# Four-layer trunk mixing attention, short convolution, conformer convolution and gated FFNs

A Trainium2 kernel in Tile, and a series of changes to it. Each change is traced through the code, then its result is given.

The kernel runs four layers over 256 tokens, each a mixer (attention, short convolution, conformer or attention again) followed by a gated feed-forward block, with the residual held in the `h2` tiles. `Stream` loads packed weight blocks by DMA into three raw buffers and splits each piece into a rounded part on ScalarE and a remainder on VectorE, and `mm3` multiplies with three TensorE matmuls per chunk. Weight pieces are consumed strictly in the order that `plan` yields, so every `st.take()` must match that order. In attention, the generators in `work` interleave the softmax work of finished head pairs with the projections through `step`. SBUF tags (`act`, `tmp`, `tiny`) and PSUM tags (`A`, `B`, `S`) rotate fixed slots, and Tile adds the semaphores between writers and readers.

## The inputs

The reference program's inputs, by name, type and shape:

~~~text
x: float32 [1, 256, 1024]
positions: int32 [1, 256]
mix_norm_pre: float32 [4, 1024]
mix_norm_post: float32 [4, 1024]
ffn_norm_pre: float32 [4, 1024]
ffn_norm_post: float32 [4, 1024]
attn_w_qkv: float32 [2, 1024, 9216]
attn_w_o: float32 [2, 1024, 1024]
sc_w_in: float32 [1, 1024, 3072]
sc_w_conv: float32 [1, 3, 1024]
sc_w_out: float32 [1, 1024, 1024]
cc_w_pw1: float32 [1, 1024, 2048]
cc_b_pw1: float32 [1, 2048]
cc_w_dw: float32 [1, 31, 1024]
cc_b_dw: float32 [1, 1024]
cc_ln_g: float32 [1, 1024]
cc_ln_b: float32 [1, 1024]
cc_w_pw2: float32 [1, 1024, 1024]
cc_b_pw2: float32 [1, 1024]
ffn_w_in: float32 [4, 1024, 5632]
ffn_w_conv: float32 [4, 3, 5632]
ffn_w_out: float32 [4, 2816, 1024]
~~~

## The kernel

This version passes the check below.

~~~python
import math
from contextlib import ExitStack
import numpy as np
import concourse.bass as bass
import concourse.tile as tile
from concourse import mybir
from concourse._compat import with_exitstack
F32 = mybir.dt.float32
F32R = mybir.dt.float32r
I32 = mybir.dt.int32
AF = mybir.ActivationFunctionType
ALU = mybir.AluOpType
P = 128
D = 1024
T = 256
DEPTH = 4
KD = D // P
F = 2816
KF = F // P
NH = 16
DH = 64
NQ = 4
ROT = DH // 4
THETA = 500000.0
CONV = 31
EPS_RMS = 1e-6
EPS_LN = 1e-5
BIG = 1e30
HKF = KF // 2
SLOTS = 11
NACT = 32
PE_TAPS = (13, 13, 13, 13)
SPLIT = 60
EVERY = 3
LAG = 8
NCST = 2 * P + ROT // 2
PCOLS = {}
def _col(name, n):
    PCOLS[name] = sum(v[1] for v in PCOLS.values()), n
for _l in range(DEPTH):
    for _n in ("mpre", "mpost", "fpre", "fpost"):
        _col(f"{_n}{_l}", KD)
    for _j in range(3):
        _col(f"fconv{_l}_{_j}", 2 * KF)
for _j in range(3):
    _col(f"sconv{_j}", KD)
for _j in range(CONV):
    _col(f"dw{_j}", KD)
_col("bpw1", 2 * KD)
_col("bdw", KD)
_col("lng", KD)
_col("lnb", KD)
_col("bpw2", KD)
NPAR = sum(v[1] for v in PCOLS.values())
def plan():
    nt = 3 * NH * DH
    for l in range(DEPTH):
        kind, j = l % 3, l // 3
        if kind == 0:
            for quad in range(NQ):
                for what, g in QUAD:
                    if what == "v":
                        for k0 in (0, 4):
                            yield "attn_w_qkv", j, k0, 4, 2 * nt + (g * NH + 4 * quad) * DH, 2 * P
                    else:
                        c = (g * NH + 4 * quad + 2 * (what == "b")) * DH
                        yield "attn_w_qkv", j, 0, KD, c, P
                        yield "attn_w_qkv", j, 0, KD, nt + c, P
            for d in range(KD):
                yield "attn_w_o", j, 0, KD, d * P, P
        elif kind == 1:
            for step in sc_steps():
                if step[0] == "col":
                    for c in (D, 2 * D, 0):
                        yield "sc_w_in", j, 0, KD, c + step[1] * P, P
                elif step[0] == "slab":
                    yield "sc_w_out", j, step[1], 1, 0, D
                elif step[1] % 2 == 0:
                    yield "sc_w_out", j, SC_HEAD, KD - SC_HEAD, step[1] * P, 2 * P
        else:
            for k in range(KD):
                yield "cc_w_pw1", j, 0, KD, k * P, P
                yield "cc_w_pw1", j, 0, KD, D + k * P, P
            for d in range(KD):
                yield "cc_w_pw2", j, 0, KD, d * P, P
        for step in ffn_steps():
            if step[0] == "col":
                for c in (0, F):
                    yield "ffn_w_in", l, 0, KD, c + step[1] * P, P
            elif step[0] == "slab":
                yield "ffn_w_out", l, step[1], 1, 0, D
            else:
                yield "ffn_w_out", l, FF_HEAD, KF - FF_HEAD, step[1] * P, P
QUAD = (("a", 0), ("a", 1), ("v", 0), ("a", 2), ("v", 1), ("b", 0), ("v", 2), ("b", 1), ("b", 2))
FF_HEAD = KF - 8
SC_HEAD = KD - 4
def steps(n, head, held, start):
    s = 0
    for i in range(n):
        yield "col", i
        for _ in range(3):
            if i >= start and s <= i - 3 and s < head - held:
                yield "slab", s
                s += 1
    while s < head:
        yield "slab", s
        s += 1
    for d in range(KD):
        yield "tail", d
def ffn_steps():
    return steps(KF, FF_HEAD, 4, 6)
def sc_steps():
    return steps(KD, SC_HEAD, 2, 5)
class Stream:
    def __init__(self, nc, raw_pool, w_pool, slots, ahead, blocks):
        self.nc = nc
        self.raw_pool, self.w_pool = raw_pool, w_pool
        self.slots, self.ahead = slots, ahead
        self.blocks = blocks
        self.pieces = []
        self.loaded = 0
        self.copied = 0
        self.prepped = 0
        self.used = 0
        self.held = 0
        self.raw, self.parts = {}, {}
    def add(self, n, room):
        if not self.pieces or self.pieces[-1][0] < 0:
            start = 0
        else:
            b, c, m = self.pieces[-1]
            start = b * room + c // P + m
        b, c = divmod(start, room)
        assert c + n <= room
        self.pieces.append((b, c * P, n))
    def load(self, upto, between=None):
        while self.loaded < min(upto, len(self.blocks)):
            b = self.loaded
            t = self.raw_pool.tile([P, 2 * KD * P], F32, tag="raw", name="raw")
            if between:
                self.nc.sync.dma_start(out=t[:, :KD * P], in_=self.blocks[b][:, :KD * P])
                between()
                self.nc.sync.dma_start(out=t[:, KD * P:], in_=self.blocks[b][:, KD * P:])
            else:
                self.nc.sync.dma_start(out=t, in_=self.blocks[b])
            self.raw[b] = t
            self.loaded += 1
    def first(self):
        b, c, n = self.pieces[self.copied]
        self.load(b + self.ahead)
        hi = self.w_pool.tile([P, KD * P], F32R, tag="whi", name="whi")[:, :n * P]
        lo = self.w_pool.tile([P, KD * P], F32R, tag="wlo", name="wlo")[:, :n * P]
        raw = self.raw[b][:, c:c + n * P]
        self.nc.scalar.copy(out=hi, in_=raw)
        self.parts[self.copied] = hi, lo, raw
        self.copied += 1
    def second(self):
        hi, lo, raw = self.parts[self.prepped]
        self.nc.vector.tensor_tensor(out=lo, in0=raw, in1=hi.bitcast(F32), op=ALU.subtract)
        self.prepped += 1
    def copy(self, margin=1):
        if self.copied < min(len(self.pieces), self.used - self.held + self.slots - margin):
            self.first()
    def diff(self):
        if self.prepped < self.copied:
            self.second()
    def pump(self, most=2, margin=1):
        for _ in range(most):
            if self.copied < min(len(self.pieces), self.used - self.held + self.slots - margin):
                self.first()
            if self.prepped < self.copied - 1:
                self.second()
    def take(self, cols=P):
        if self.copied <= self.used:
            self.first()
        if self.prepped <= self.used:
            self.second()
        hi, lo, _ = self.parts.pop(self.used)
        n = self.pieces[self.used][2]
        self.used += 1
        return (hi.rearrange("p (k c) -> p k c", c=cols), lo.rearrange("p (k c) -> p k c", c=cols), n * P // cols)
@with_exitstack
def trunk_kernel(ctx: ExitStack, tc: tile.TileContext, xT, pos, params, consts, masks, w8, out):
    nc = tc.nc
    cp = ctx.enter_context(tc.tile_pool(name="cp", bufs=1))
    rawp = ctx.enter_context(tc.tile_pool(name="rawp", bufs=3))
    wp = ctx.enter_context(tc.tile_pool(name="wp", bufs=SLOTS))
    ap = ctx.enter_context(tc.tile_pool(name="ap", bufs=1))
    ps = ctx.enter_context(tc.tile_pool(name="ps", bufs=1, space=bass.MemoryType.PSUM))
    st = Stream(nc, rawp, wp, SLOTS, 3, [w8[i] for i in range(w8.shape[0])])
    for _, _, _, nk, _, cols in plan():
        st.add(nk * cols // P, 2 * KD)
    par = cp.tile([P, NPAR], F32, name="par")
    cst = cp.tile([P, NCST], F32, name="cst")
    ident = cst[:, 0:P]
    ones = cst[:, P:2 * P]
    freq = cst[:, 2 * P:NCST]
    msk = cp.tile([P, 2, 512], F32, name="msk")
    h2 = [cp.tile([P, 2, T], F32, name=f"h{k}") for k in range(KD // 2)]
    h = [h2[k // 2][:, k % 2, :] for k in range(KD)]
    ctab = cp.tile([P, 2, T], F32, name="ctab")
    stab = cp.tile([P, 2, T], F32, name="stab")
    bg = cp.tile([P, KD], F32, name="bg")
    def pc(name, k):
        o, n = PCOLS[name]
        return par[:, o + k:o + k + 1]
    counter = [0]
    def act(dt=F32, tag="act", bufs=NACT, shape=(P, 2, T)):
        counter[0] += 1
        return ap.tile(list(shape), dt, tag=tag, name=f"{tag}{counter[0]}", bufs=bufs)
    def two():
        t = act(F32R)
        return t[:, 0, :], t[:, 1, :]
    def tmp():
        return act(F32, "tmp", 9, (P, T))
    def tiny(n=2):
        return act(F32, "tiny", 16, (P, n))
    def psum(tag="A"):
        counter[0] += 1
        return ps.tile([P, 512], F32, tag=tag, name=f"ps{tag}{counter[0]}", bufs={"A": 4, "B": 3, "S": 1}[tag])
    def mm3(o, whi, wlo, x, first, last):
        nc.tensor.matmul(o, lhsT=whi, rhs=x[0], start=first, stop=False)
        nc.tensor.matmul(o, lhsT=whi, rhs=x[1], start=False, stop=False)
        nc.tensor.matmul(o, lhsT=wlo, rhs=x[0], start=False, stop=last)
    def TT(out, a, b, op):
        nc.vector.tensor_tensor(out=out, in0=a, in1=b, op=op)
    def STT(out, a, s, b, op0, op1):
        nc.vector.scalar_tensor_tensor(out=out, in0=a, scalar=s, in1=b, op0=op0, op1=op1)
    def scaled(out, a, s, b=0.0):
        nc.scalar.activation(out=out, in_=a, func=AF.Identity, scale=s, bias=b)
    def perm(a):
        return a.rearrange("p (i j) -> p j i", j=4)
    def unperm(a):
        return a.rearrange("p (j i) -> p i j", j=4)
    def rstd_of(accs, eps):
        ms = psum("S")
        for i, acc in enumerate(accs):
            for c in range(2):
                nc.tensor.matmul(ms[:, c:c + 1], lhsT=acc[:, c * P:(c + 1) * P], rhs=ones[:, 0:1],
                                 start=i == 0 and c == 0, stop=i == len(accs) - 1, skip_group_check=True)
        v, y, u, r = tiny(), tiny(), tiny(), tiny()
        nc.scalar.activation(out=y, in_=ms[:, 0:2], func=AF.Sqrt, bias=epss[eps])
        nc.vector.tensor_scalar(out=v, in0=ms[:, 0:2], scalar1=eps, scalar2=-0.5, op0=ALU.add, op1=ALU.mult)
        nc.vector.reciprocal(out=y, in_=y)
        for c in range(2):
            STT(u[:, c:c + 1], y[:, c:c + 1], y[:, c:c + 1], v[:, c:c + 1], ALU.mult, ALU.mult)
        STT(r, u, 1.5, y, ALU.add, ALU.mult)
        return r
    def spread(r):
        rb = psum("S")[:, :T]
        for c in range(2):
            nc.tensor.matmul(rb[:, c * P:(c + 1) * P], lhsT=r[:, c:c + 1].to_broadcast([P, P]), rhs=ident,
                             start=True, stop=True)
        return rb
    def warm(n):
        o = psum("B")[:, :T]
        for _ in range(n):
            nc.tensor.matmul(o, lhsT=ident, rhs=cst[:, :T], start=True, stop=True)
    def spread_later(r):
        rb = act()[:, 0, :]
        return rb, lambda: nc.scalar.copy(out=rb, in_=spread(r))
    epss = {}
    for eps in (EPS_RMS, EPS_LN):
        epss[eps] = cp.tile([P, 1], F32, name=f"eps{len(epss)}")
        nc.vector.memset(epss[eps], eps)
    def bc2(a):
        return a.rearrange("p (s t) -> p s t", s=1).to_broadcast([P, 2, T])
    def boundary(mg, rb, gain, permuted=False):
        xs = [None] * KD
        def hi(k):
            x = two()
            src = perm(h[k]) if permuted else h[k]
            v = [a.rearrange("p (j i) -> p j i", j=4) for a in x] if permuted else x
            scaled(v[0], src, pc(gain, k))
            xs[k] = x, v, src
        def lo(k):
            x, v, src = xs[k]
            STT(v[1], src, pc(gain, k), v[0].bitcast(F32), ALU.mult, ALU.subtract)
            xs[k] = x
        sq = []
        def square(q):
            s = act()
            if permuted:
                for e in range(2):
                    nc.scalar.activation(out=s[:, e, :].rearrange("p (j i) -> p j i", j=4), in_=perm(h[2 * q + e]),
                                         func=AF.Square)
            else:
                nc.scalar.activation(out=s, in_=h2[q], func=AF.Square)
            sq.append(s)
        NP = KD // 2
        if mg is None:
            for q in range(NP):
                for k in (2 * q, 2 * q + 1):
                    hi(k)
                if q == 0:
                    st.copy()
                for k in (2 * q, 2 * q + 1):
                    lo(k)
                if q == 0:
                    st.diff()
            for q in range(NP):
                st.copy()
                square(q)
                st.diff()
            st.copy()
            st.diff()
        elif not gain:
            for q in range(NP):
                TT(mg[q], mg[q], bc2(rb), ALU.mult)
                if q:
                    TT(h2[q - 1], h2[q - 1], mg[q - 1], ALU.add)
                    nc.sync.dma_start(out=out[q - 1], in_=h2[q - 1])
            TT(h2[NP - 1], h2[NP - 1], mg[NP - 1], ALU.add)
            nc.sync.dma_start(out=out[NP - 1], in_=h2[NP - 1])
        else:
            for e in range(2):
                TT(mg[0][:, e, :], mg[0][:, e, :], rb, ALU.mult)
            for e in range(2):
                TT(h[e], h[e], mg[0][:, e, :], ALU.add)
                hi(e)
            for q in range(1, NP):
                TT(mg[q], mg[q], bc2(rb), ALU.mult)
                lo(2 * q - 2)
                lo(2 * q - 1)
                TT(h2[q], h2[q], mg[q], ALU.add)
                hi(2 * q)
                hi(2 * q + 1)
                square(q - 1)
            lo(KD - 2)
            lo(KD - 1)
            square(NP - 1)
        if not gain:
            return None, None
        a = sq[0]
        for s in sq[1:]:
            TT(a, a, s, ALU.add)
        acc = tmp()
        TT(acc, a[:, 0, :], a[:, 1, :], ALU.add)
        return xs, acc
    def split(x, src):
        nc.scalar.copy(out=x[0], in_=src)
        TT(x[1], src, x[0].bitcast(F32), ALU.subtract)
    def ramp(xs, os):
        ws = [st.take() for _ in os]
        alone = [i == 0 or os[i - 1].tensor is not o.tensor for i, o in enumerate(os)]
        def second(k):
            for o, (whi, wlo, _) in zip(os, ws):
                nc.tensor.matmul(o, lhsT=whi[:, k, :], rhs=xs[k][1], start=False, stop=k == KD - 1,
                                 skip_group_check=True)
        for k in range(KD):
            for o, (whi, wlo, _), a in zip(os, ws, alone):
                nc.tensor.matmul(o, lhsT=whi[:, k, :], rhs=xs[k][0], start=k == 0 and a, stop=False,
                                 skip_group_check=True)
                nc.tensor.matmul(o, lhsT=wlo[:, k, :], rhs=xs[k][0], start=False, stop=False,
                                 skip_group_check=True)
            if k:
                second(k - 1)
        second(KD - 1)
        return os
    def start_norm(xs, acc, os):
        ramp(xs, os)
        return rstd_of([acc], EPS_RMS)
    def between():
        st.diff()
        st.copy()
    def halves(t):
        return [t[:, e * T:(e + 1) * T] for e in range(2)]
    def column(xs, o, hook=None):
        whi, wlo, n = st.take()
        for k in range(n):
            if hook and k == 3:
                hook()
            mm3(o, whi[:, k, :], wlo[:, k, :], xs[k], k == 0, k == n - 1)
        return o
    class Out:
        def __init__(self, gain, permuted=False, bias=None):
            nc.scalar.preload_act_table(AF.Sqrt)
            self.gain, self.permuted, self.bias = gain, permuted, bias
            self.mg = [None] * (KD // 2)
            self.acc = []
            self.n = 0
        def evac(self, d, o):
            if self.mg[d // 2] is None:
                self.mg[d // 2] = act()
            m, s = self.mg[d // 2][:, d % 2, :], tmp()
            mv, ov, sv = m, o, s[:]
            if self.permuted:
                mv = m.rearrange("p (i j) -> p i j", j=4)
                ov = unperm(o)
                sv = sv.rearrange("p (i j) -> p i j", j=4)
            if self.bias is None:
                nc.scalar.activation(out=sv, in_=ov, func=AF.Square)
                scaled(mv, ov, pc(self.gain, d))
            else:
                nc.scalar.activation(out=sv, in_=ov, func=AF.Square, bias=pc(self.bias, d))
                scaled(mv, ov, pc(self.gain, d), bg[:, d:d + 1])
            self.acc.append(s)
            self.n += 1
            if len(self.acc) == 2 and self.n < KD:
                TT(s, s, self.acc.pop(0), ALU.add)
        def end(self):
            r = rstd_of(self.acc, EPS_RMS)
            warm(2)
            rb = spread(r)
            warm(4)
            return self.mg, rb
    class Slabs:
        def __init__(self):
            self.banks = None
        def at(self, d):
            return self.banks[d % 4][:, (d // 4) * T:(d // 4 + 1) * T]
        def mm(self, d, w, x, first=False, last=False):
            o = self.at(d)
            for i, (a, b) in enumerate(((w[0], x[0]), (w[0], x[1]), (w[1], x[0]))):
                nc.tensor.matmul(o, lhsT=a, rhs=b, start=first and i == 0, stop=last and i == 2,
                                 skip_group_check=True)
        def add(self, x):
            first = self.banks is None
            if first:
                self.banks = [psum("A") for _ in range(KD // 2)]
            whi, wlo, _ = st.take()
            for d in range(KD):
                self.mm(d, (whi[:, d, :], wlo[:, d, :]), x, first and d < 4)
        def tail(self, d, xs):
            e = KD // len(xs)
            if d % e == 0:
                self.w = st.take(e * P)
            whi, wlo, n = self.w
            cols = slice((d % e) * P, (d % e + 1) * P)
            for k in range(n):
                self.mm(d, (whi[:, k, cols], wlo[:, k, cols]), xs[k], False, k == n - 1)
            return self.at(d)
    def taps3(srcs, names, ks, between=None):
        ts = [tmp() for _ in srcs]
        for t, src, k in zip(ts, srcs, ks):
            scaled(t, src, pc(names + "2", k))
        if between:
            between()
        for j, sh in (("1", 1), ("0", 2)):
            for t, src, k in zip(ts, srcs, ks):
                STT(t[:, sh:T], src[:, 0:T - sh], pc(names + j, k), t[:, sh:T], ALU.mult, ALU.add)
        return ts
    def ffn(l, mg, rb):
        xs, acc = boundary(mg, rb, f"fpre{l}")
        gs = []
        pend = []
        def gate(last=False):
            ts = pend.pop(0)
            TT(ts[1], ts[0], ts[1], ALU.mult)
            x = two()
            nc.scalar.copy(out=x[0], in_=ts[1])
            st.diff()
            TT(x[1], ts[1], x[0].bitcast(F32), ALU.subtract)
            st.copy()
            gs.append(x)
        def evac(bank, f):
            u = act()
            TT(u, bank[:].rearrange("p (s t) -> p s t", s=2), bc2(rb), ALU.mult)
            ts = taps3([u[:, e, :] for e in range(2)], f"fconv{l}_", (f, KF + f), between)
            nc.scalar.activation(out=ts[0], in_=ts[0], func=AF.Silu)
            pend.append(ts)
            if len(pend) > 1:
                gate()
            if f == KF - 1:
                gate()
        banks = [psum("A") for _ in range(4)] + [psum("B") for _ in range(3)]
        rb, scale = spread_later(start_norm(xs, acc, halves(banks[0]) + halves(banks[1])))
        nc.scalar.preload_act_table(AF.Silu)
        slabs, out_ = Slabs(), None
        for what, i in ffn_steps():
            if what == "col":
                if i > 1:
                    bank = banks[i] if i < 7 else psum("B")
                    for o in halves(bank):
                        column(xs, o, scale)
                        if scale:
                            for f in range(2):
                                evac(banks[f], f)
                        scale = None
                    evac(bank, i)
                    between()
            elif what == "slab":
                slabs.add(gs[i])
                between()
            else:
                if out_ is None:
                    out_ = Out(f"fpost{l}")
                o = slabs.tail(i, gs[FF_HEAD:])
                out_.evac(i, o)
                if out_.n < KD - 1:
                    st.pump(2)
        return out_.end()
    def short_conv(l, mg, rb):
        xs, acc = boundary(mg, rb, f"mpre{l}")
        banks = [psum(a) for a in "AAAABB"]
        os = halves(banks[0]) + [banks[1][:, :T], banks[2][:, :T]]
        rb, scale = spread_later(start_norm(xs, acc, os))
        rb2 = act()[:, 0, :]
        os.append(column(xs, banks[2][:, T:], scale))
        nc.scalar.activation(out=rb2, in_=rb, func=AF.Square)
        os.append(column(xs, banks[3][:, :T]))
        ys = []
        slabs, out_ = Slabs(), None
        for what, k in sc_steps():
            if what == "col":
                if k > 1:
                    o1, o2 = banks[4:6] if k == 2 else (psum("B"), psum("B"))
                    os = halves(o1) + [o2[:, :T]]
                    for o in os:
                        column(xs, o)
                c, hh, b = os[:3]
                os = os[3:]
                t, y = tmp(), tmp()
                nc.scalar.copy(out=t, in_=c)
                TT(t, hh, t, ALU.mult)
                TT(t, t, rb2, ALU.mult)
                u, = taps3([t], "sconv", [k], between)
                TT(y, b, rb, ALU.mult)
                TT(y, y, u, ALU.mult)
                x = two()
                nc.scalar.copy(out=x[0], in_=y)
                between()
                TT(x[1], y, x[0].bitcast(F32), ALU.subtract)
                between()
                ys.append(x)
            elif what == "slab":
                slabs.add(ys[k])
                between()
            else:
                if out_ is None:
                    out_ = Out(f"mpost{l}")
                o = slabs.tail(k, ys[SC_HEAD:])
                out_.evac(k, o)
                if out_.n < 4:
                    st.pump(1)
        return out_.end()
    def conformer(l, mg, rb):
        xs, acc = boundary(mg, rb, f"mpre{l}")
        NP = KD // 2
        banks = [[psum("A") for _ in range(2)] for _ in range(2)]
        rb, scale = spread_later(start_norm(xs, acc, halves(banks[0][0]) + halves(banks[0][1])))
        nc.scalar.preload_act_table(AF.Sigmoid)
        us, ts, os = [None] * NP, [None] * NP, [None] * NP
        def cols(q, hook=None):
            if q > 1:
                banks[q % 2] = [psum("A") for _ in range(2)]
            for bank in banks[q % 2]:
                for o in halves(bank):
                    column(xs, o, hook)
                    hook = None
        def glu(q):
            vs = [halves(bank) for bank in banks[q % 2]]
            ss = [tmp(), tmp()]
            ts[q] = [act()[:].rearrange("p s t -> p (s t)")[:, 0:32 + T] for _ in range(2)]
            us[q] = act()
            for t in ts[q]:
                nc.gpsimd.memset(t[:, 0:32], 0.0)
            for e in range(2):
                TT(ss[e], vs[e][1], rb, ALU.mult)
                nc.scalar.activation(out=ss[e], in_=ss[e], func=AF.Sigmoid, bias=pc("bpw1", KD + 2 * q + e))
            for e in range(2):
                TT(ts[q][e][:, 32:], vs[e][0], rb, ALU.mult)
            for e in range(2):
                STT(ts[q][e][:, 32:], ts[q][e][:, 32:], pc("bpw1", 2 * q + e), ss[e], ALU.add, ALU.mult)
                scaled(us[q][:, e, :], ts[q][e][:, 32:], pc(f"dw{CONV - 1}", 2 * q + e), pc("bdw", 2 * q + e))
        def taps(q, some):
            for i, j in enumerate(some):
                sh = CONV - 1 - j
                if i % EVERY == 0:
                    between()
                for e in range(2):
                    u = us[q][:, e, sh:T]
                    STT(u, ts[q][e][:, 32:32 + T - sh], pc(f"dw{j}", 2 * q + e), u, ALU.mult, ALU.add)
        def products(q, some):
            if os[q] is None:
                os[q] = [psum("B"), psum("B")]
            for j in some:
                dg = tmp()
                sh = CONV - 1 - j
                for e in range(2):
                    w = dg[:, e * P:(e + 1) * P]
                    scaled(w, ident, pc(f"dw{j}", 2 * q + e))
                    nc.tensor.matmul(os[q][e][:, :T], lhsT=w, rhs=ts[q][e][:, 32 - sh:32 - sh + T],
                                     start=j == mine[q][0], stop=j == mine[q][-1])
        def add(q):
            for e in range(2):
                TT(us[q][:, e, :], os[q][e][:, :T], us[q][:, e, :], ALU.add)
        def mean(xs, o, q):
            for e in range(2):
                nc.tensor.matmul(o, lhsT=ones, rhs=xs[:, e, :], start=q == 0 and e == 0, stop=q == NP - 1 and e == 1)
        mine = [list(range(CONV - 1 - n, CONV - 1)) for n in PE_TAPS]
        rest = [list(range(CONV - 1 - n)) for n in PE_TAPS]
        cols(1, scale)
        glu(0)
        for q in range(NP):
            cut = len(rest[q]) * SPLIT // 100
            taps(q, rest[q][:cut])
            products(q, mine[q][:8])
            if q + 1 < NP:
                glu(q + 1)
            products(q, mine[q][8:])
            if q + 2 < NP:
                cols(q + 2)
            taps(q, rest[q][cut:])
            add(q)
        nc.scalar.preload_act_table(AF.Sqrt)
        mu = psum("S")[:, :T]
        for q in range(NP):
            mean(us[q], mu, q)
        sq = []
        for q in range(NP):
            TT(us[q], us[q], bc2(mu), ALU.subtract)
            sq.append(act())
            nc.scalar.activation(out=sq[q], in_=us[q], func=AF.Square)
        for q in (1, 2):
            TT(sq[0], sq[0], sq[q], ALU.add)
        warm(8)
        r = rstd_of([s[:, e, :] for s in (sq[0], sq[3]) for e in range(2)], EPS_LN)
        warm(2)
        rb = spread(r)
        warm(4)
        nc.scalar.preload_act_table(AF.Silu)
        ys = []
        for q in range(NP):
            TT(us[q], us[q], bc2(rb), ALU.mult)
            for e in range(2):
                k = 2 * q + e
                u = us[q][:, e, :]
                nc.scalar.activation(out=u, in_=u, func=AF.Silu, scale=pc("lng", k), bias=pc("lnb", k))
                x = two()
                nc.scalar.copy(out=x[0], in_=u)
                ys.append(x)
            if q:
                for k in (2 * q - 2, 2 * q - 1):
                    TT(ys[k][1], us[q - 1][:, k % 2, :], ys[k][0].bitcast(F32), ALU.subtract)
        for k in (KD - 2, KD - 1):
            TT(ys[k][1], us[-1][:, k % 2, :], ys[k][0].bitcast(F32), ALU.subtract)
        out_ = Out(f"mpost{l}", bias="bpw2")
        for d, o in enumerate(ramp(ys, [psum("A")[:, :T] for _ in range(4)])):
            out_.evac(d, o)
            st.pump(2)
        for d in range(4, KD):
            o = column(ys, psum("B")[:, :T])
            out_.evac(d, o)
            if out_.n < KD - 1:
                st.pump(2)
        return out_.end()
    SWAP = [(i + 8) % 16 if i < 16 else i for i in range(32)]
    def attention(l, mg, rb):
        sines, turned = rotary() if l == 0 else (None, None)
        xs, acc = boundary(mg, rb, f"mpre{l}", True)
        if l == 0:
            sines()
        ct, sn = act(), act()
        work = []
        qk = {}
        vs = {}
        ys = [None] * (NH // 2)
        first = [psum("A") for _ in range(2)]
        os4 = halves(first[0]) + halves(first[1])
        rt = []
        if l == 0:
            for o in os4:
                column(xs, o)
        else:
            rt.append(start_norm(xs, acc, os4))
            nc.scalar.preload_act_table(AF.Exp)
        def scale():
            rb = spread(rt[0])
            TT(ct, ctab, bc2(rb), ALU.mult)
            TT(sn, stab, bc2(rb), ALU.mult)
        later = []
        def rope(o, key):
            ov = o.rearrange("p (s t) -> p s t", s=2)
            sh, t = act(), act()
            def one():
                nc.vector.stream_shuffle(out=sh, in_=ov, mask=SWAP)
                TT(t, ov, ct, ALU.mult)
            def two_():
                TT(sh, sh, sn, ALU.mult)
                TT(t, t, sh, ALU.add)
            later.extend([one, two_])
            qk[key] = t
        def fill():
            if later:
                later.pop(0)()
            else:
                st.pump(1)
        def before():
            rt.append(rstd_of([acc], EPS_RMS))
            turned()
            nc.scalar.preload_act_table(AF.Exp)
        def ropes():
            scale()
            for a in waiting:
                rope(*a)
            while later and l > 0:
                later.pop(0)()
        def value(quad, g, hook=None):
            ws = [st.take(2 * P) for _ in range(2)]
            o = psum("A")
            at = (1, 0) if l == 0 else (0, 2)
            for c in range(2):
                if c:
                    fill()
                    step()
                oc = o[:, c * T:(c + 1) * T]
                for k in range(KD):
                    if hook and (c, k) == at:
                        hook()
                    whi, wlo, n = ws[k // 4]
                    xh, xl = [x[:, c * P:(c + 1) * P] for x in xs[k]]
                    nc.tensor.matmul(oc, lhsT=xh, rhs=whi[:, k % 4, :], start=k == 0, stop=False)
                    nc.tensor.matmul(oc, lhsT=xh, rhs=wlo[:, k % 4, :], start=False, stop=False)
                    nc.tensor.matmul(oc, lhsT=xl, rhs=whi[:, k % 4, :], start=False, stop=k == KD - 1)
            v = act()
            for c in range(2):
                scaled(v[:, c, :], o[:, c * T:(c + 1) * T], rt[0][:, c:c + 1])
            vs[quad, g] = v
        def scores(pair, hp, c):
            o = psum("B")
            rows = slice(hp * DH, (hp + 1) * DH)
            cols = slice(c * P, (c + 1) * P)
            for g in range(3):
                t = qk[pair, g]
                if g == 0:
                    nc.tensor.matmul(o[:, 0:T], lhsT=t[rows, 0, cols], rhs=t[rows, 1, :], start=True, stop=True)
                else:
                    nc.tensor.matmul(o[:, (1 + g) * P:(2 + g) * P], lhsT=t[rows, 0, cols], rhs=t[rows, 1, cols],
                                     start=True, stop=True)
            s = act()[:].rearrange("p s t -> p (s t)")
            mn, sm, rl = tiny(1), tiny(1), tiny(1)
            nc.vector.tensor_tensor_reduce(out=s, in0=o, in1=msk[:, c, :], scale=1.0, scalar=3e38,
                                           op0=ALU.add, op1=ALU.min, accum_out=mn)
            nc.scalar.activation(out=s, in_=s, func=AF.Exp, scale=-1.0, bias=mn, accum_out=sm)
            fill()
            nc.vector.reciprocal(out=rl, in_=sm)
            nc.vector.tensor_scalar(out=s, in0=s, scalar1=rl, scalar2=None, op0=ALU.mult)
            return s
        def turn(s, pt, c):
            o = psum("B")
            for b in range(4):
                nc.tensor.transpose(o[:, b * P:(b + 1) * P], s[:, b * P:(b + 1) * P], ident)
            for b in range(2):
                nc.scalar.copy(out=pt[b][:, :, c * P:(c + 1) * P],
                               in_=o[:, b * T:(b + 1) * T].rearrange("p (b t) -> p b t", b=2))
        def weigh(pair, pts):
            o = psum("B")
            quad, q2 = divmod(pair, 2)
            def mm(hp, g, kc, cols, blk, first, last):
                col = (2 * q2 + hp) * DH
                nc.tensor.matmul(o[hp * DH:(hp + 1) * DH, cols], lhsT=vs[quad, g][:, kc, col:col + DH],
                                 rhs=pts[hp][blk // 2][:, blk % 2, cols], start=first, stop=last)
            for kc in range(2):
                for hp in range(2):
                    mm(hp, 0, kc, slice(0, T), kc, kc == 0, False)
            for g in (1, 2):
                for c in range(2):
                    for hp in range(2):
                        mm(hp, g, c, slice(c * P, (c + 1) * P), 1 + g, False, g == 2 and c == 1)
            ys[pair] = two()
            split(ys[pair], o[:, :T])
        def pair_work(pair):
            while later:
                later.pop(0)()
            pts = [(act(), act()) for _ in range(2)]
            todo = []
            for hp in range(2):
                for c in range(2):
                    todo.append((scores(pair, hp, c), pts[hp], c))
                    if len(todo) > 2:
                        turn(*todo.pop(0))
                    yield
            for t in todo:
                turn(*t)
                yield
            weigh(pair, pts)
            yield
        wait = [0]
        def step():
            if wait[0]:
                wait[0] -= 1
                return
            while work:
                try:
                    next(work[0])
                    return
                except StopIteration:
                    work.pop(0)
        def qk_block(key, hook=None):
            o = psum("A")
            column(xs, o[:, 0:T], hook)
            st.pump(1)
            step()
            fill()
            column(xs, o[:, T:2 * T])
            st.pump(1)
            step()
            fill()
            rope(o[:], key)
        waiting = []
        for quad in range(NQ):
            for what, g in QUAD:
                if what == "v":
                    if waiting and l == 0:
                        value(quad, g, before)
                    else:
                        value(quad, g, ropes if waiting else None)
                        waiting = []
                    st.pump(2)
                    step()
                    fill()
                    fill()
                    continue
                pair = 2 * quad + (what == "b")
                if pair == 0 and g < 2:
                    waiting.append((first[g][:], (0, g)))
                else:
                    qk_block((pair, g), ropes if waiting else None)
                    waiting = []
                if g == 2:
                    work.append(pair_work(pair))
                    wait[0] = LAG if pair == 0 else 0
        ws = [st.take() for _ in range(4)]
        st.held = 4
        os = [psum("A")[:, :T] for _ in range(4)]
        for k in range(KD):
            while work and (ys[k] is None or k < KD - 1):
                step()
                st.pump(1)
                if ys[k] is not None:
                    break
            for o, (whi, wlo, _) in zip(os, ws):
                mm3(o, whi[:, k, :], wlo[:, k, :], ys[k], k == 0, k == KD - 1)
        st.held = 0
        out_ = Out(f"mpost{l}", permuted=True)
        for d, o in enumerate(os):
            out_.evac(d, o)
            st.pump(2)
        for d in range(4, KD):
            o = column(ys, psum("B")[:, :T])
            out_.evac(d, o)
            if out_.n < KD - 1:
                st.pump(2)
        return out_.end()
    def rotary():
        nf = ROT // 2
        pf, ang, kf, a2 = tmp()[:, :2], tmp()[:, :2 * nf], tmp()[:, :2 * nf], tmp()[:, :2 * nf]
        tabs = [act()[:, :, :P] for _ in range(2)]
        for t, v in zip(tabs, (1.0, 0.0)):
            nc.gpsimd.memset(t, v)
        magic = 1.5 * 2.0 ** 23
        two_pi = 2.0 * math.pi
        def TS(out, a, s1, op0, s2=None, op1=None):
            nc.gpsimd.tensor_scalar(out=out, in0=a, scalar1=s1, scalar2=s2, op0=op0, **({} if op1 is None else {"op1": op1}))
        nc.gpsimd.tensor_copy(out=pf, in_=pi_)
        for c in range(2):
            TS(ang[:, c * nf:(c + 1) * nf], freq, pf[:, c:c + 1], ALU.mult)
        for e in (20, 10, 0):
            period = two_pi * 2.0 ** e
            parts, rest = [], period
            for _ in range(3):
                q = 2.0 ** (math.floor(math.log2(abs(rest))) - 12)
                c = round(rest / q) * q
                parts.append(c)
                rest -= c
            parts.append(float(np.float32(rest)))
            TS(kf, ang, float(np.float32(1.0 / period)), ALU.mult)
            TS(kf, kf, magic, ALU.add)
            TS(kf, kf, -magic, ALU.add)
            for c in parts:
                TS(a2, kf, -c, ALU.mult)
                nc.gpsimd.tensor_tensor(out=ang, in0=ang, in1=a2, op=ALU.add)
        lim = float(np.nextafter(np.float32(math.pi), np.float32(0)))
        TS(ang, ang, lim, ALU.min, -lim, ALU.max)
        def sines():
            STT(a2, ang, -1.0, ang, ALU.mult, ALU.max)
            nc.vector.tensor_scalar(out=a2, in0=a2, scalar1=-1.0, scalar2=math.pi / 2, op0=ALU.mult, op1=ALU.add)
            for t, a, sign in zip(tabs, (a2, ang), (1.0, -1.0)):
                for half in range(2):
                    for r in range(2):
                        nc.scalar.activation(out=t[:, :, half * DH + r * nf:half * DH + (r + 1) * nf],
                                             in_=a.rearrange("p (c f) -> p c f", c=2), func=AF.Sin,
                                             scale=sign if r == 0 else 1.0)
            nc.scalar.preload_act_table(AF.Sqrt)
        def turned():
            o = psum("B")
            for i, t in enumerate(tabs):
                for c in range(2):
                    nc.tensor.transpose(o[:, i * T + c * P:i * T + (c + 1) * P], t[:, c, :], ident)
            for i, tab in enumerate((ctab, stab)):
                oi = o[:, i * T:(i + 1) * T]
                nc.scalar.copy(out=tab[:, 1, :], in_=oi)
                scaled(tab[:, 0, :], oi, -1.0 / math.sqrt(DH))
        return sines, turned
    with tc.manual_schedule():
        pi_ = cp.tile([P, 2], I32, name="pi")
        nc.scalar.dma_start(out=par[:, 0:KD], in_=params[:, 0:KD])
        nc.scalar.dma_start(out=pi_, in_=pos)
        nc.scalar.preload_act_table(AF.Sin)
        nc.sync.dma_start(out=h2[0], in_=xT[0])
        def rest():
            for q in range(1, KD // 2):
                nc.sync.dma_start(out=h2[q], in_=xT[q])
        st.load(1, rest)
        nc.sync.dma_start(out=cst, in_=consts)
        st.load(3)
        nc.sync.dma_start(out=msk, in_=masks)
        nc.sync.dma_start(out=par[:, KD:], in_=params[:, KD:])
        mg, rb = None, None
        for l in range(DEPTH):
            mg, rb = (attention, short_conv, conformer)[l % 3](l, mg, rb)
            if l == 0:
                o0, o1 = PCOLS["bpw2"][0], PCOLS["mpost2"][0]
                TT(bg, par[:, o0:o0 + KD], par[:, o1:o1 + KD], ALU.mult)
            mg, rb = ffn(l, mg, rb)
        boundary(mg, rb, None)
def _consts():
    c = np.zeros((P, NCST), np.float32)
    c[:, :P] = np.eye(P)
    c[:, P:2 * P] = 1.0 / D
    inv = (np.float32(THETA) ** (-np.arange(0, ROT, 2, dtype=np.float32) / np.float32(ROT))).astype(np.float32)
    c[:, 2 * P:] = inv
    p = np.arange(T)
    t = (p % 64) * 4 + p // 64
    m = np.zeros((P, 2, 512), np.float32)
    for ch in range(2):
        tq = t[ch * P:(ch + 1) * P, None]
        d0 = tq - t[None, :]
        tk = t[None, ch * P:(ch + 1) * P]
        m[:, ch, :T] = np.where((d0 >= 0) & (d0 <= 128), 0.0, BIG)
        m[:, ch, T:T + P] = np.where((tq % 4 == tk % 4) & (tk <= tq), 0.0, BIG)
        m[:, ch, T + P:] = np.where((tq % 16 == tk % 16) & (tk <= tq), 0.0, BIG)
    return c, m
def _pack(a):
    total = sum(nk * cols for _, _, _, nk, _, cols in plan())
    flat = np.empty((P, total), np.float32)
    at = 0
    for name, j, k0, nk, c, cols in plan():
        w = a[name][j, k0 * P:(k0 + nk) * P, c:c + cols]
        flat[:, at:at + nk * cols] = w.reshape(nk, P, cols).transpose(1, 0, 2).reshape(P, -1)
        at += nk * cols
    w8 = flat.reshape(P, -1, 2 * KD * P).transpose(1, 0, 2)
    par = np.zeros((P, NPAR), np.float32)
    def put(name, v):
        o, n = PCOLS[name]
        par[:, o:o + n] = np.asarray(v).reshape(n, P).T
    for l in range(DEPTH):
        put(f"mpre{l}", a["mix_norm_pre"][l])
        put(f"mpost{l}", a["mix_norm_post"][l])
        put(f"fpre{l}", a["ffn_norm_pre"][l])
        put(f"fpost{l}", a["ffn_norm_post"][l])
        for j in range(3):
            put(f"fconv{l}_{j}", a["ffn_w_conv"][l][j])
    for j in range(3):
        put(f"sconv{j}", a["sc_w_conv"][0][j])
    for j in range(CONV):
        put(f"dw{j}", a["cc_w_dw"][0][j])
    put("bpw1", a["cc_b_pw1"][0])
    put("bdw", a["cc_b_dw"][0])
    put("lng", a["cc_ln_g"][0])
    put("lnb", a["cc_ln_b"][0])
    put("bpw2", a["cc_b_pw2"][0])
    cst, msk = _consts()
    pos = np.asarray(a["positions"]).reshape(64, 4).T.reshape(2, P).T
    return {
        "xT": np.asarray(a["x"]).reshape(T, KD // 2, 2, P).transpose(1, 3, 2, 0),
        "pos": pos,
        "params": par,
        "consts": cst,
        "masks": msk,
        "w8": w8,
    }
def kernel(**inputs):
    import concourse.bacc as _bacc
    from concourse.bass_utils import run_bass_kernel_spmd as _run
    packed = _pack({k: np.asarray(v) for k, v in inputs.items()})
    nc = _bacc.Bacc("TRN2", target_bir_lowering=False, num_devices=1)
    arrays, args = {}, []
    for name, a in packed.items():
        a = np.ascontiguousarray(a)
        arrays[f"in_{name}_dram"] = a
        args.append(nc.dram_tensor(f"in_{name}_dram", a.shape, mybir.dt.from_np(a.dtype), kind="ExternalInput").ap())
    o = nc.dram_tensor("out_0_dram", (KD // 2, P, 2, T), F32, kind="ExternalOutput").ap()
    with tile.TileContext(nc) as tc:
        trunk_kernel(tc, *args, o)
    r = _run(nc, [arrays], core_ids=[0])
    got = r.results[0]["out_0_dram"]
    return got.transpose(3, 0, 2, 1).reshape(1, T, D)
~~~

## The check

Each version is built for the chip and then run in the instruction-level simulator with its race detector on. The run must end, and the outputs must be finite and agree with the reference within bounds. A version can fail by a data race (a PSUM bank conflict among them), a semaphore race, a deadlock, NaN or inf, wrong values, a read of memory that it has not written, or a refusal by the build. The simulator fills memory that was never written with NaN and refuses most reads of bytes that still belong to an earlier tile. Tile gives a tile its slot at its first write; tiles of one tag take their slots in the order in which the code first writes them, while other ready work may be reordered; a deadlock over slots is found when the kernel is built.

## Change 1, to the kernel above

~~~diff
--- before.py
+++ after.py
@@ -29,8 +29,9 @@
 HKF = KF // 2
 SLOTS = 11
 NACT = 32
-PE_TAPS = (13, 13, 13, 13)
+PE_TAPS = (13, 13, 13, 15)
 SPLIT = 60
+FIRST = 10
 EVERY = 3
 LAG = 8
 NCST = 2 * P + ROT // 2
@@ -58,7 +59,7 @@
         kind, j = l % 3, l // 3
         if kind == 0:
             for quad in range(NQ):
-                for what, g in QUAD:
+                for what, g in order(quad):
                     if what == "v":
                         for k0 in (0, 4):
                             yield "attn_w_qkv", j, k0, 4, 2 * nt + (g * NH + 4 * quad) * DH, 2 * P
@@ -91,6 +92,8 @@
                 yield "ffn_w_out", l, step[1], 1, 0, D
             else:
                 yield "ffn_w_out", l, FF_HEAD, KF - FF_HEAD, step[1] * P, P
+def order(quad):
+    return [(a[0], int(a[1])) for a in ("a0 a1 v0 a2 v1 b0 b1 b2 v2" if quad == NQ - 1 else "a0 a1 v0 a2 v1 b0 v2 b1 b2").split()]
 QUAD = (("a", 0), ("a", 1), ("v", 0), ("a", 2), ("v", 1), ("b", 0), ("v", 2), ("b", 1), ("b", 2))
 FF_HEAD = KF - 8
 SC_HEAD = KD - 4
@@ -239,12 +242,13 @@
                 nc.tensor.matmul(ms[:, c:c + 1], lhsT=acc[:, c * P:(c + 1) * P], rhs=ones[:, 0:1],
                                  start=i == 0 and c == 0, stop=i == len(accs) - 1, skip_group_check=True)
         v, y, u, r = tiny(), tiny(), tiny(), tiny()
+        nc.vector.tensor_scalar(out=v, in0=ms[:, 0:2], scalar1=eps, scalar2=None, op0=ALU.add)
         nc.scalar.activation(out=y, in_=ms[:, 0:2], func=AF.Sqrt, bias=epss[eps])
-        nc.vector.tensor_scalar(out=v, in0=ms[:, 0:2], scalar1=eps, scalar2=-0.5, op0=ALU.add, op1=ALU.mult)
-        nc.vector.reciprocal(out=y, in_=y)
-        for c in range(2):
-            STT(u[:, c:c + 1], y[:, c:c + 1], y[:, c:c + 1], v[:, c:c + 1], ALU.mult, ALU.mult)
-        STT(r, u, 1.5, y, ALU.add, ALU.mult)
+        nc.vector.reciprocal(out=v, in_=v)
+        TT(u, y, y, ALU.mult)
+        TT(r, y, v, ALU.mult)
+        STT(u, u, -0.5, v, ALU.mult, ALU.mult)
+        STT(r, u, 1.5, r, ALU.add, ALU.mult)
         return r
     def spread(r):
         rb = psum("S")[:, :T]
@@ -340,7 +344,7 @@
     def split(x, src):
         nc.scalar.copy(out=x[0], in_=src)
         TT(x[1], src, x[0].bitcast(F32), ALU.subtract)
-    def ramp(xs, os):
+    def ramp(xs, os, hook=None):
         ws = [st.take() for _ in os]
         alone = [i == 0 or os[i - 1].tensor is not o.tensor for i, o in enumerate(os)]
         def second(k):
@@ -355,11 +359,14 @@
                                  skip_group_check=True)
             if k:
                 second(k - 1)
+        if hook:
+            hook()
         second(KD - 1)
         return os
     def start_norm(xs, acc, os):
-        ramp(xs, os)
-        return rstd_of([acc], EPS_RMS)
+        r = []
+        ramp(xs, os, lambda: r.append(rstd_of([acc], EPS_RMS)))
+        return r[0]
     def between():
         st.diff()
         st.copy()
@@ -562,6 +569,8 @@
                 TT(ts[q][e][:, 32:], vs[e][0], rb, ALU.mult)
             for e in range(2):
                 STT(ts[q][e][:, 32:], ts[q][e][:, 32:], pc("bpw1", 2 * q + e), ss[e], ALU.add, ALU.mult)
+        def begin(q):
+            for e in range(2):
                 scaled(us[q][:, e, :], ts[q][e][:, 32:], pc(f"dw{CONV - 1}", 2 * q + e), pc("bdw", 2 * q + e))
         def taps(q, some):
             for i, j in enumerate(some):
@@ -595,10 +604,12 @@
         for q in range(NP):
             cut = len(rest[q]) * SPLIT // 100
             taps(q, rest[q][:cut])
-            products(q, mine[q][:8])
+            products(q, mine[q][:FIRST])
             if q + 1 < NP:
                 glu(q + 1)
-            products(q, mine[q][8:])
+            products(q, mine[q][FIRST:])
+            if q + 1 < NP:
+                begin(q + 1)
             if q + 2 < NP:
                 cols(q + 2)
             taps(q, rest[q][cut:])
@@ -774,6 +785,8 @@
             for t in todo:
                 turn(*t)
                 yield
+            while (pair // 2, 2) not in vs:
+                yield True
             weigh(pair, pts)
             yield
         wait = [0]
@@ -781,12 +794,12 @@
             if wait[0]:
                 wait[0] -= 1
                 return
-            while work:
+            for w in list(work):
                 try:
-                    next(work[0])
-                    return
+                    if not next(w):
+                        return
                 except StopIteration:
-                    work.pop(0)
+                    work.remove(w)
         def qk_block(key, hook=None):
             o = psum("A")
             column(xs, o[:, 0:T], hook)
@@ -800,8 +813,10 @@
             rope(o[:], key)
         waiting = []
         for quad in range(NQ):
-            for what, g in QUAD:
+            for what, g in order(quad):
                 if what == "v":
+                    while later and quad == NQ - 1 and g == 2:
+                        later.pop(0)()
                     if waiting and l == 0:
                         value(quad, g, before)
                     else:
@@ -820,7 +835,7 @@
                     waiting = []
                 if g == 2:
                     work.append(pair_work(pair))
-                    wait[0] = LAG if pair == 0 else 0
+                    wait[0] = LAG if pair == 0 else 1
         ws = [st.take() for _ in range(4)]
         st.held = 4
         os = [psum("A")[:, :T] for _ in range(4)]
~~~

The change moves two convolution taps of the last pair to TensorE, reorders the last quad of attention, rewrites `rstd_of`, lets `ramp` run a hook, and splits the first tap out of `glu` into `begin`. Two things are to be checked: whether `weigh` runs only once `vs[quad, 2]` is set, and whether every `us[q]` is written before `taps(q, ...)` reads it.

`pair_work` runs `while (pair // 2, 2) not in vs:` with `yield True` directly in front of `weigh(pair, pts)`. `value` stores `vs[quad, g] = v` after its matmuls and both `scaled` calls, and `weigh` looks up under `quad, q2 = divmod(pair, 2)`. The lookup therefore follows the store, and this place holds.

`glu(q)` still creates `us[q] = act()`, but the only `scaled(us[q][:, e, :], ...)` now stands in `begin`. `begin` has one call, `begin(q + 1)` under `if q + 1 < NP`, so it receives 1, 2 and 3. After `glu(0)` the loop opens with `taps(0, rest[0][:cut])`, where `cut` is 17 * 60 // 100 = 10. Tap 0 has `sh` = 30, and its `STT` takes `us[0][:, 0, 30:256]` both as output and as addend.

The first write of that tile is thus the instruction that reads it. The 32 `act` slots were all used by earlier layers, so the addend is bytes of an earlier `act` tile. A chip would sum onto that stale data and lose tap 30 and `bdw` for pair 0.

Verdict: it reads memory that it has not written, or goes out of bounds.

Result: the version read memory that it had not written, or went out of bounds.

~~~text
RuntimeError: Attempt to read data for sbuf tensor act822_9900 (id: 1253) accessed memory that's potentially conflicting with
  - act722_8423 (line 213, id: 1091)
~~~

## Change 2, to the kernel above

~~~diff
--- before.py
+++ after.py
@@ -29,8 +29,9 @@
 HKF = KF // 2
 SLOTS = 11
 NACT = 32
-PE_TAPS = (13, 13, 13, 13)
+PE_TAPS = (13, 13, 13, 15)
 SPLIT = 60
+FIRST = 10
 EVERY = 3
 LAG = 8
 NCST = 2 * P + ROT // 2
~~~

The change raises the last entry of `PE_TAPS` from 13 to 15 and defines a constant `FIRST`. Two things are to be checked: whether `mine[3]` and `rest[3]` together apply each tap once, with one `start` and one `stop` on each bank of `os[3]`, and whether the additional `dg` tiles of tag `tmp` get their slots without a deadlock.

`mine[3]` is `range(31 - 1 - 15, 30)`, taps 15 to 29, and `rest[3]` is `range(15)`, taps 0 to 14. Tap 30 comes from the `scaled` in `glu`. `products` still cuts at 8, so it issues taps 15 to 22 and then 23 to 29. Both flags follow `mine[q][0]` and `mine[q][-1]`: `start` falls on tap 15 and `stop` on tap 29, once in each of the two separate `B` tiles. Each tap is applied once. `FIRST` is read nowhere.

Each `dg` has two halves written by `scaled` on ScalarE, each read by one matmul. Tag `tmp` has 9 slots, so of 15 tiles the tenth waits for both matmuls of the first. Those matmuls stand earlier in the code and, besides their `dg` halves, wait only for `ts[3]` and the `B` slots. `add(2)`, the last reader of `os[2]`, precedes `products(3, ...)`, so two of the three `B` slots become free. No wait points forward.

`taps(3, ...)` now calls `between` 5 times instead of 7; `take` itself calls `first` and `second` for a piece that is not ready.

Verdict: it passes the check.

Result: the version passed the check.

## Change 3, to the kernel above

~~~diff
--- before.py
+++ after.py
@@ -239,12 +239,13 @@
                 nc.tensor.matmul(ms[:, c:c + 1], lhsT=acc[:, c * P:(c + 1) * P], rhs=ones[:, 0:1],
                                  start=i == 0 and c == 0, stop=i == len(accs) - 1, skip_group_check=True)
         v, y, u, r = tiny(), tiny(), tiny(), tiny()
+        nc.vector.tensor_scalar(out=v, in0=ms[:, 0:2], scalar1=eps, scalar2=None, op0=ALU.add)
         nc.scalar.activation(out=y, in_=ms[:, 0:2], func=AF.Sqrt, bias=epss[eps])
-        nc.vector.tensor_scalar(out=v, in0=ms[:, 0:2], scalar1=eps, scalar2=-0.5, op0=ALU.add, op1=ALU.mult)
-        nc.vector.reciprocal(out=y, in_=y)
-        for c in range(2):
-            STT(u[:, c:c + 1], y[:, c:c + 1], y[:, c:c + 1], v[:, c:c + 1], ALU.mult, ALU.mult)
-        STT(r, u, 1.5, y, ALU.add, ALU.mult)
+        nc.vector.reciprocal(out=v, in_=v)
+        TT(u, y, y, ALU.mult)
+        TT(r, y, v, ALU.mult)
+        STT(u, u, -0.5, v, ALU.mult, ALU.mult)
+        STT(r, u, 1.5, r, ALU.add, ALU.mult)
         return r
     def spread(r):
         rb = psum("S")[:, :T]
@@ -340,7 +341,7 @@
     def split(x, src):
         nc.scalar.copy(out=x[0], in_=src)
         TT(x[1], src, x[0].bitcast(F32), ALU.subtract)
-    def ramp(xs, os):
+    def ramp(xs, os, hook=None):
         ws = [st.take() for _ in os]
         alone = [i == 0 or os[i - 1].tensor is not o.tensor for i, o in enumerate(os)]
         def second(k):
~~~

The change rewrites the arithmetic of `rstd_of` around the reciprocal of the variance and gives `ramp` an optional `hook` parameter. Two things are to be checked: whether the in-place updates of `v`, `u` and `r` leave one Newton step of the reciprocal square root in `r`, and whether the existing callers of `ramp` emit the same instructions with the new parameter.

`ones` holds 1/D, so `ms` is the mean square. VectorE writes `v = ms + eps`, and ScalarE writes `y` as the square root of the same sum through `bias=epss[eps]`. Then `v` becomes 1/v, `u` becomes y², and `r` becomes y/v. `STT(u, u, -0.5, v, ...)` gives -0.5·y²/v, and `STT(r, u, 1.5, r, ...)` gives (1.5 - 0.5·y²/v)·y/v.

Each overwritten value has had its last use: the sum is needed only by the reciprocal, y² only by the first `STT`, and `y` is never overwritten. With r0 = y/v, the term y²/v is v·r0², so this is one Newton step for the reciprocal square root. A relative error e in `y` shrinks to about 1.5e². The operations cover both columns of the [P, 2] tiles at once, and Tile orders each read after its write.

`ramp` gains `hook=None`, but its body never reads the name. `start_norm` calls `ramp(xs, os)` and the conformer calls `ramp(ys, [...])`, both with two arguments, so the same matmuls are emitted.

Verdict: it passes the check.

Result: the version passed the check.

## Change 4, to the kernel above

~~~diff
--- before.py
+++ after.py
@@ -774,6 +774,8 @@
             for t in todo:
                 turn(*t)
                 yield
+            while (pair // 2, 2) not in vs:
+                yield True
             weigh(pair, pts)
             yield
         wait = [0]
@@ -781,12 +783,12 @@
             if wait[0]:
                 wait[0] -= 1
                 return
-            while work:
+            for w in list(work):
                 try:
-                    next(work[0])
-                    return
+                    if not next(w):
+                        return
                 except StopIteration:
-                    work.pop(0)
+                    work.remove(w)
         def qk_block(key, hook=None):
             o = psum("A")
             column(xs, o[:, 0:T], hook)
~~~

The change makes `pair_work` yield `True` until `vs[pair // 2, 2]` exists, and makes `step` try the next generator in `work` when one yields `True`. Two things are to be checked: whether the loop in `step` ends and still drives every pair to its `weigh`, and whether the `act` and PSUM `B` slots suffice in any order of pairs that `step` produces.

`step` iterates a copy, `list(work)`, so it ends. A plain `yield` gives `None` and returns; a finished generator is removed and the next one tried in the same call. A pair needs seven steps, the seventh being `weigh`, and each item but quad 0's `a0` and `a1` calls `step` twice. Odd pairs are appended after `b2`, when `v2` is already stored. Pair 0 idles 8 calls and weighs in quad 1; pair 2 starts inside `value(1, 2)` and weighs in quad 2. Pairs 4 and 6 get two steps at `v1`, two at `b0`, the fifth inside `value`, the sixth after its store, and weigh at `b1`. `yield True` is never reached, so pairs run 0 to 7 in turn, and pair 7 takes its seven steps in the projection at `k` = 0 to 6.

One pair at a time therefore holds its four `pts` and at most three score tiles of tag `act`. A step makes at most two `B` tiles, one in `scores` and one in `turn`, and each has its readers in that same call. The three `B` slots suffice, and no `act` tile lives longer than with the old loop.

Verdict: it passes the check.

Result: the version passed the check.
